# A change to a kernel

A Trainium2 kernel in raw Bass. Each change is traced through the code before it is run; then its result is given, and at the end why.

## The inputs

From the reference program:

~~~python
D_MODEL = 1024
BATCH = 1
SEQ = 512
DEPTH = 1
EPS = 1e-6
NEG_INF = -1e30
DN_HEADS = 4
DN_DK = 128
DN_DV = 128
DN_KEY_W = DN_HEADS * DN_DK
DN_VAL_W = DN_HEADS * DN_DV
DN_CONV = 4
DN_CHUNK = 64
N_DIR = 2
DA_GROUPS = ((128, 1), (512, 4), (2048, 16))
DA_HEADS = 4
DA_HD = 128
DA_W = len(DA_GROUPS) * DA_HEADS * DA_HD
RP_BUCKETS = 32
RP_MAX_DIST = 1024
PEER_HEADS = 8
PEER_NKEYS = 128
PEER_QDIM = 256
PEER_TOPK = 16
PEER_EXPERTS = PEER_NKEYS * PEER_NKEYS
PEER_TOKEN_BLOCK = 128
IN_WIDTHS = (DN_KEY_W, DN_KEY_W, DN_VAL_W, DN_VAL_W, N_DIR * DN_HEADS, N_DIR * DN_HEADS,
             DA_W, DA_W, DA_W, D_MODEL, D_MODEL)
DEPTH_2 = 2
GRID_W = 64
CTX_LEN = 256
HEAD_DIM = 64
GLA_HEADS = 4
NA_HEADS = 6
SWA_HEADS = 6
SWA_KV_HEADS = 2
GLA_W = GLA_HEADS * HEAD_DIM
NA_W = NA_HEADS * HEAD_DIM
SWA_W = SWA_HEADS * HEAD_DIM
SWA_KV_W = SWA_KV_HEADS * HEAD_DIM
MIX_WIDTH = GLA_W + NA_W + SWA_W
GLA_RANK = 16
GLA_TAU = 16.0
GLA_CHUNK = 64
NA_KH = 8
NA_KW = 16
def setup_inputs(seed=0):
    out = dict(first_inputs(seed))
    for name, value in second_inputs(seed + 1).items():
        if name != "x":
            out[name + "_2"] = value
    return out
def setup_inputs(seed=0):
    import zlib
    import numpy as np
    out = dict(_drawn_inputs(seed))
    spreads = {}
    factors = {'dn_out_norm': 3.353,
     'rel_bias': 2.728,
     'norm_final': 2.684,
     'norm_mix_2': 3.917,
     'norm_ffn_2': 2.669,
     'gla_wa2_f_2': 2.932,
     'gla_wa2_b_2': 2.67,
     'gla_norm_2': 7.765,
     'na_rpb_2': 8.0,
     'swa_sink_2': 8.0}
    for name, (base, spread) in spreads.items():
        noise = np.random.default_rng([zlib.crc32(name.encode()), seed]).standard_normal(out[name].shape)
        drawn = base * np.exp(spread * noise) if base else spread * noise
        out[name] = jnp.asarray(drawn.astype(out[name].dtype))
    for name, factor in factors.items():
        out[name] = (out[name] * factor).astype(out[name].dtype)
    return out
~~~

## The kernel

This version passes the check below. Parts that the changes do not touch are left out, as marked.

~~~python
import math
from contextlib import ExitStack, contextmanager
import concourse.bass as bass
import numpy as np
from concourse import mybir
from concourse.alu_op_type import AluOpType as ALU
F32 = mybir.dt.float32
F32R = mybir.dt.float32r
U32 = mybir.dt.uint32
ACT = mybir.ActivationFunctionType
AX = mybir.AxisListType
P = 128
BANK = 512
D = 1024
# ... lines 15 to 37 left out
FF_PARTS = (8, 8, 6)
RIGHT_EDGE = 8
H_X, H_SH, H_C, H_SHC, H_W = 0, T, T + 16, T + 16 + TC, T + 32 + TC
FULL, TOKENS = ((H_X, T), (H_C, TC + 2)), ((H_X, T // 2), (T // 2, T // 2 + 2))
TZ, TQ_GLA, TK_GLA, TV_GLA, TQ_SWA, TK_SWA, TQ_NA, TK_NA, TV_NA, TV_SWA, TG_GLA = \
    0, 1, 3, 5, 7, 10, 12, 15, 18, 21, 22
PROJ_TILES = 24
def da_reach(g):
    window, dil = DA_GROUPS[g]
# ... lines 47 to 65 stand in the diff
        def sb(name, shape, dt=F32):
            k.uid += 1
            return cx.enter_context(k.nc.sbuf_tensor(f"{name}_{k.uid}", shape, dt, side=side))
        yield sb
class Chain:
    def __init__(self, eng, sem):
        self.eng, self.sem, self.n = eng, sem, 0
    def mark(self, ins):
        ins.then_inc(self.sem, 1)
# ... lines 75 to 88 left out
            for dst, src in pairs:
                sp.dma_start(dst, src).then_inc(loaded, 16)
            sp.wait_ge(loaded, 16 * len(pairs))
def chunks_of(n):
    return [(c, min(BANK, n - c)) for c in range(0, n, BANK)]
class Ring:
    SLOTS = 4
    def __init__(self, k, cx, sb, width, slots):
        self.slots = slots
# ... lines 98 to 105 stand in the diff
def weight_ring(k, width=KD * P, slots=Ring.SLOTS):
    with ExitStack() as cx, buffers(k) as sb:
# ... lines 108 to 114 stand in the diff
    B = Ring.SLOTS // pieces if pieces < 4 else 2
    U = B * pieces
    rounds = tiles // B
    per_slot = U // Ring.SLOTS
    assert rounds * B == tiles and B * banks <= 8 and U % Ring.SLOTS == 0
    base = list(ring.filled)
    with stage(k, f"{name}_high", f"{name}_low", f"{name}_used", f"{name}_acted",
               f"{name}_evicted", f"{name}_own") as (block, high, low, used, acted, evicted, own):
        def turns(eng, turn):
# ... lines 124 to 128 left out
        def _(sp):
            def fetch(src, tile, u, j):
                s = j % Ring.SLOTS
                sp.dma_start(ring.raw[:, s, 0:src[j % len(src)].shape[2]],
                             src[j % len(src)][tile, :, :]).then_inc(ring.arrived[s], 16)
            def turn(i, first):
                for j in range(U):
                    if not (first and j < Ring.SLOTS):
                        sp.wait_ge(low, i * U + j - Ring.SLOTS + 1)
                    if not (first and ring.ahead and j < Ring.SLOTS):
# ... lines 139 to 144 left out
        def splitting(eng, i, j, first):
            s = j % Ring.SLOTS
            eng.wait_ge(ring.arrived[s], base[s] * 16 + (i * per_slot + j // Ring.SLOTS + 1) * 16)
            if not (first and j < 2):
                eng.wait_ge(used, i * U + j - 1)
            return w[j % pieces].shape[2]
        def evict_behind(i, j, first, evict):
            if j % pieces == 0 and not (first and j == 0):
                evict(i * B + j // pieces - 1, (j // pieces - 1) % B)
        @block.scalar
        def _(eng):
# ... lines 156 to 158 left out
            def turn(i, first):
                for j in range(U):
                    n = splitting(eng, i, j, first)
                    nc.scalar.activation(ring.hi[:, j % 2, 0:n], ring.raw[:, j % Ring.SLOTS, 0:n],
                                         ACT.Copy).then_inc(high, 1)
                    if act:
                        evict_behind(i, j, first, evict)
# ... lines 166 to 169 left out
        def _(eng):
            def evict(tile, slot):
# ... lines 172 to 175 left out
                dve(tile, slot, slot * banks, eng, own).then_inc(evicted, 1)
            def turn(i, first):
                for j in range(U):
                    n = w[j % pieces].shape[2]
                    eng.wait_ge(high, i * U + j + 1)
                    nc.vector.tensor_tensor(ring.lo[:, j % 2, 0:n], ring.raw[:, j % Ring.SLOTS, 0:n],
                                            ring.hi[:, j % 2, 0:n].bitcast(F32),
                                            ALU.subtract).then_inc(low, 1)
                    if dve:
                        evict_behind(i, j, first, evict)
# ... lines 186 to 189 left out
        def _(pe):
            def turn(i, first):
                for j in range(U):
                    slot = j // pieces
                    if j % pieces == 0 and not first:
# ... lines 195 to 214 left out
        ring.filled[s] = base[s] + rounds * per_slot
    ring.ahead = then is not None
class Part:
    def __init__(self, w, banks, slots, plan, act=None, dve=None, hold=0, on_pe=None, on_act=None,
                 on_dve=None, before=None, hooks_first=False, turn=0):
        self.w, self.banks, self.slots, self.plan = w, banks, slots, plan
        self.act, self.dve, self.hold = act, dve, hold
        self.on_pe, self.on_act, self.on_dve, self.hooks_first = on_pe, on_act, on_dve, hooks_first
        self.before, self.turn = before, turn
        self.tiles, self.pieces = w[0].shape[0], len(w)
def flow(k, name, ring, extra, make, on_sp=None):
    nc, ps = k.nc, k.ps
    names = ("high", "low", "used", "freed", "ready") + extra
    BURST = 3
    with stage(k, *[f"{name}_{n}" for n in names]) as (block, *sems):
        s = dict(zip(names, sems))
        parts = make(s)
        units, first, done = [], [], 0
        for part in parts:
            first.append(len(units))
# ... lines 235 to 239 left out
        for n in range(N + 1):
            if n and units[n - 1][2] == units[n - 1][0].pieces - 1:
                part, tile, _ = units[n - 1]
                waiting.append((part, tile, (tile + part.turn) % part.slots * part.banks, n - 1))
            while waiting and (n == N or len(due[n]) < BURST) and \
                    (n == N or n >= first[parts.index(waiting[0][0])] + waiting[0][0].hold):
                due[n].append(waiting.pop(0))
        def raw_of(n):
            part, tile, piece = units[n]
            return ring.raw[:, (n0 + n) % ring.slots, 0:part.w[piece].shape[2]]
        def local(n):
            return n - first[parts.index(units[n][0])]
# ... lines 252 to 257 left out
        def _(sp):
            for n, (part, tile, piece) in enumerate(units):
                if n >= ring.slots:
                    sp.wait_ge(s["low"], n - ring.slots + 1)
                sp.dma_start(raw_of(n), part.w[piece][tile, :, :])\
                    .then_inc(ring.arrived[(n0 + n) % ring.slots], 16)
# ... lines 264 to 266 left out
        def _(eng):
            for n in range(N + 1):
                if n < N:
                    part, tile, piece = units[n]
                    width = part.w[piece].shape[2]
                    eng.wait_ge(ring.arrived[(n0 + n) % ring.slots],
                                16 * ((n0 + n) // ring.slots + 1))
                    wait_from(eng, s["used"], n - 1)
                    nc.scalar.activation(ring.hi[:, n % 2, 0:width], raw_of(n), ACT.Copy)\
                        .then_inc(s["high"], 1)
# ... lines 277 to 285 left out
        def _(eng):
            for n in range(N + 1):
                if n < N:
                    part, tile, piece = units[n]
                    width = part.w[piece].shape[2]
                    eng.wait_ge(s["high"], n + 1)
                    nc.vector.tensor_tensor(ring.lo[:, n % 2, 0:width], raw_of(n),
                                            ring.hi[:, n % 2, 0:width].bitcast(F32),
                                            ALU.subtract).then_inc(s["low"], 1)
# ... lines 295 to 303 left out
        def _(pe):
            holder, begun, seen = {}, 0, 0
            for n, (part, tile, piece) in enumerate(units):
                bank0 = (tile + part.turn) % part.slots * part.banks
# ... lines 308 to 340 left out
def split(k, name, x, out, tiles, n):
    nc = k.nc
    hi, lo = out
    with stage(k, f"{name}_high", f"{name}_low") as (block, high, low):
        @block.scalar
        def _(act):
            for t in range(tiles):
                nc.scalar.activation(hi[:, t, 0:n], x[:, t, 0:n], ACT.Copy).then_inc(high, 1)
        @block.vector
        def _(dve):
            for t in range(tiles):
                dve.wait_ge(high, t + 1)
                nc.vector.tensor_tensor(lo[:, t, 0:n], x[:, t, 0:n], hi[:, t, 0:n].bitcast(F32),
                                        ALU.subtract).then_inc(low, 1)
            dve.wait_ge(low, tiles)
def rmsnorm(k, name, x, tiles, n, out, ones, denom, scale, shift=None, groups=None, parts=None,
            root=None, again=False):
    nc, ps = k.nc, k.ps
    groups = groups or [list(range(tiles))]
    order = [t for g in groups for t in g]
    spans = chunks_of(n)
    jobs = [(g, c0, cn) for g in groups for c0, cn in spans]
    paired = all(len(g) % 2 == 0 for g in groups)
    token_parts = [(0, 0, min(n, T))] + ([(1, T, n - T)] if n > T else [])
    with buffers(k) as sb, stage(k, f"{name}_squared", f"{name}_added", f"{name}_summed",
                                 f"{name}_meaned", f"{name}_rooted", f"{name}_scaled",
                                 f"{name}_own", f"{name}_high") as \
            (block, squared, added, summed, meaned, rooted, scaled, own, high):
        root = sb("root", [P, len(groups), n]) if root is None else root
        @block.scalar
        def _(act):
            if not again:
                for t in order:
                    nc.scalar.activation(out[:, t, 0:n], x[:, t, 0:n], ACT.Square)\
                        .then_inc(squared, 1)
                for j, (g, c0, cn) in enumerate(jobs):
                    r = root[:, groups.index(g), c0:c0 + cn]
                    act.wait_ge(meaned, j + 1)
                    nc.scalar.activation(r, r, ACT.Sqrt).then_inc(rooted, 1)
            if parts:
                for j, t in enumerate(order):
                    act.wait_ge(scaled, j + 1)
                    for part, c0, cn in token_parts:
                        last = nc.scalar.activation(parts[0][:, t, c0:c0 + cn],
                                                    out[:, t, c0:c0 + cn], ACT.Identity,
                                                    bias=shift(t, part) if shift else 0.0)
                    last.then_inc(high, 1)
        if not again:
            @block.tensor
            def _(pe):
                for j, (g, c0, cn) in enumerate(jobs):
                    before = sum(len(h) for h in groups[:groups.index(g)])
                    if j >= 8:
                        pe.wait_ge(meaned, j - 7)
                    step = 2 if paired else 1
                    for i in range(0, len(g), step):
                        if paired:
                            pe.wait_ge(added, (before + i) // 2 + 1)
                        else:
                            pe.wait_ge(squared, before + i + 1)
                        last = nc.tensor.matmul(ps[:, j % 8, 0:cn], ones, out[:, g[i], c0:c0 + cn],
                                                start=(i == 0), stop=(i + step == len(g)))
                    last.then_inc(summed, 1)
        if parts and not shift:
            @block.gpsimd
            def _(pool):
                for j, t in enumerate(order):
                    if j % 2:
                        pool.wait_ge(high, j + 1)
                        nc.gpsimd.tensor_tensor(parts[1][:, t, 0:n], out[:, t, 0:n],
                                                parts[0][:, t, 0:n].bitcast(F32), ALU.subtract)
        @block.vector
        def _(dve):
            if not again:
                if paired:
                    for i in range(0, len(order), 2):
                        a, b = (out[:, t, 0:n] for t in order[i:i + 2])
                        dve.wait_ge(squared, i + 2)
                        nc.vector.tensor_tensor(a, a, b, ALU.add).then_inc(added, 1)
                for j, (g, c0, cn) in enumerate(jobs):
                    dve.wait_ge(summed, j + 1)
                    nc.vector.tensor_scalar(root[:, groups.index(g), c0:c0 + cn], ps[:, j % 8, 0:cn],
                                            1.0 / denom, EPS, ALU.mult, ALU.add).then_inc(meaned, 1)
                for j, (g, c0, cn) in enumerate(jobs):
                    r = root[:, groups.index(g), c0:c0 + cn]
                    dve.wait_ge(rooted, j + 1)
                    nc.vector.reciprocal(r, r).then_inc(own, 1)
                dve.wait_ge(own, len(jobs))
            def low(j):
                t = order[j]
                if shift or j % 2 == 0:
                    dve.wait_ge(high, j + 1)
                    for part, c0, cn in token_parts:
                        o, hi = out[:, t, c0:c0 + cn], parts[0][:, t, c0:c0 + cn].bitcast(F32)
                        if shift:
                            nc.vector.scalar_tensor_tensor(parts[1][:, t, c0:c0 + cn], o,
                                                           shift(t, part), hi, ALU.add, ALU.subtract)
                        else:
                            nc.vector.tensor_tensor(parts[1][:, t, c0:c0 + cn], o, hi, ALU.subtract)
            for j, t in enumerate(order):
                which = next(i for i, g in enumerate(groups) if t in g)
# ... lines 442 to 445 left out
                last.then_inc(scaled, 1)
                if parts and j >= 2:
                    low(j - 2)
            if parts:
                for j in range(max(0, len(order) - 2), len(order)):
                    low(j)
def norm_split(k, name, x, n, scale, shift=None, parts=None, root=None, again=False):
    with buffers(k) as sb:
        room = sb("normed", [P, KD, n])
        rmsnorm(k, name, x, KD, n, room, k.ones, D, scale, shift, parts=parts, root=root,
                again=again)
def keep_warm(k, bank, n):
    for _ in range(n):
        k.nc.tensor.matmul(k.ps[:, bank, :], k.ones, k.square, start=True, stop=True)
def attention(k, name, units, dv, nseg, span):
# ... lines 461 to 476 left out
    with buffers(k) as sb, stage(k, f"{name}_scored", f"{name}_biased", f"{name}_probs",
                                 f"{name}_turned", f"{name}_evA", f"{name}_evD", f"{name}_summed",
                                 f"{name}_normed", f"{name}_oturned", f"{name}_odone",
                                 f"{name}_own") as \
            (block, scored, biased, probs, turned, kept_act, kept_dve, summed, normed, oturned, odone,
             own):
# ... lines 483 to 489 left out
        def columns(un):
            out, at = [], 0
            for seg in un["segs"]:
                out.append((at, *seg))
                at += seg[4].shape[-1]
            return out, at
        @block.tensor
        def _(pe):
# ... lines 498 to 502 left out
            for u in range(n_units + LAG + 2):
# ... lines 504 to 526 left out
                if 0 <= u - LAG - 1 < n_units:
# ... lines 528 to 535 left out
                    last.then_inc(summed, 1)
                if u >= LAG + 2 and (u - LAG - 2) % per == per - 1:
                    turn_output((u - LAG - 2) // per)
        def keep(eng, g, copy):
            v, j0, n = shared[g]
            eng.wait_ge(turned, g + 1)
            wait_from(eng, summed, v - 1)
# ... lines 543 to 568 left out
        def _(dve):
            chain = Chain(dve, own)
            for u in range(n_units + LAG + 1):
                if u < n_units:
# ... lines 573 to 581 left out
                    for i, (at, bank, c0, _, _, bias) in enumerate(cols):
                        n = bias.shape[-1]
                        last = nc.vector.tensor_tensor_reduce(
                            out=s_sb[:, u % (LAG + 1), at:at + n],
# ... lines 586 to 595 left out
                if u > LAG:
                    v = u - LAG - 1
                    dve.wait_ge(summed, v + 1)
# ... lines 599 to 604 left out
def dilated_attention(k, io, x, scale, out):
# ... lines 606 to 609 left out
    with buffers(k) as sb:
# ... lines 611 to 615 left out
        with buffers(k) as sb_x:
            xn = split_pair(sb_x, "xn", KD, T)
            norm_split(k, "norm_mix", x, T, scale, parts=xn, root=k.mix_root)
# ... lines 619 to 624 left out
            with buffers(k) as sb2, stage(k, "dv_w0", "dv_w1", "dv_bias", "dv_high", "dv_low",
# ... lines 626 to 631 left out
                arrived = (w0, w1)
                @block.sync
                def _(sp):
                    for u in range(PARTS * G):
                        wait_from(sp, low, u - 1)
                        g, part_no = divmod(u, PARTS)
                        sp.dma_start(raw[:, u % 2, :],
                                     io["w_dav"][g, :, part_no * HK * BANK:(part_no + 1) * HK * BANK])\
                            .then_inc(arrived[u % 2], 16)
# ... lines 641 to 664 left out
                def _(act):
                    for u in range(PARTS * G + 1):
                        if u < PARTS * G:
                            act.wait_ge(arrived[u % 2], 16 * (u // 2 + 1))
                            wait_from(act, products, (u - 1) * TB)
                            nc.scalar.activation(hi[:, u % 2, :], raw[:, u % 2, :], ACT.Copy)\
                                .then_inc(high, 1)
# ... lines 672 to 679 left out
                def _(dve):
                    for u in range(PARTS * G):
                        dve.wait_ge(high, u + 1)
# ... lines 683 to 686 left out
        for h in range(H):
            for n in range(TB):
                segs, vals = [], []
                for g in range(G):
                    lo, hi = max(0, n - reach[g]), min(TB, n + reach[g] + 1)
                    at = H * sum(spans[:g]) + h * spans[g] + (lo - n + reach[g]) * P
# ... lines 693 to 699 left out
def gated_delta(k, io, x, scale, out):
    nc, ps = k.nc, k.ps
    H, C = DN_HEADS, 3 * DN_HEADS
    LEFT = DN_CONV // 2
    PADDED = T + DN_CONV - 1
    with buffers(k) as sb:
# ... lines 706 to 717 left out
        with buffers(k) as sb2:
# ... lines 719 to 743 left out
            with buffers(k) as sb3, stage(k, "dn_conv_done", "dn_silu", "dn_own_dve",
# ... lines 745 to 761 left out
                def _(dve):
# ... lines 763 to 788 left out
                    nc.vector.tensor_tensor(tmp[:, 0, :, :], gates["decay_all"][:, :, :],
                                            gates["gcum"][:, :, :], ALU.subtract).then_inc(pre, 1)
# ... lines 791 to 825 left out
        with buffers(k) as sb2, stage(k, "l2_sq", "l2_sum", "l2_mean", "l2_root", "l2_inv",
# ... lines 827 to 831 left out
            def _(act):
                for c in range(2 * H):
                    nc.scalar.activation(sq[:, c, :], mixed[:, c, :], ACT.Square).then_inc(squared, 1)
                act.wait_ge(meaned, 1)
                nc.scalar.activation(root[:, :], root[:, :], ACT.Sqrt).then_inc(rooted, 1)
# ... lines 837 to 842 left out
            def _(pe):
                for c in range(2 * H):
                    pe.wait_ge(squared, c + 1)
# ... lines 846 to 849 left out
                last.then_inc(summed, 1)
# ... lines 851 to 866 left out
            def _(dve):
                dve.wait_ge(summed, 1)
                nc.vector.tensor_scalar(root[:, :], ps[:, 0, 0:2 * H * TB], EPS, None, ALU.add)\
                    .then_inc(meaned, 1)
                dve.wait_ge(rooted, 1)
# ... lines 872 to 927 left out
def delta_solve(k, mixed, k_tok, v_tok, gates, intra, q_dec, u_all, w_all):
# ... lines 929 to 933 left out
    with buffers(k) as sb:
# ... lines 935 to 950 left out
        for g0 in range(0, len(batches), G):
# ... lines 952 to 954 left out
            with stage(k, "ds_pre", "ds_diff", "ds_dec", "ds_own", "ds_strict", "ds_pool", "ds_c",
# ... lines 956 to 960 left out
                def _(pe):
# ... lines 962 to 1022 left out
                    for i, _ in group:
                        pe.wait_ge(joined, i + 1)
                        pe.wait_ge(pooled, i + 1)
# ... lines 1026 to 1033 left out
                def _(pool):
                    for i, (d, t) in group:
# ... lines 1036 to 1038 left out
                        nc.gpsimd.tensor_tensor(kbg[i], k_tok[:, t, :, :],
                                                per_head(gates["beta_eg"][:, t, rows]), ALU.mult)\
                            .then_inc(pooled, 1)
# ... lines 1042 to 1080 left out
                def _(dve):
# ... lines 1082 to 1103 left out
                    for lv in range(LEVELS - 1):
                        for i, _ in group:
                            if lv:
                                dve.wait_ge(z_ready, G * (lv - 1) + i + 1)
                                nc.vector.tensor_tensor(
                                    x[:, i, :, :], x[:, i, :, :],
                                    ps[:, 2 * i, :].rearrange("p (a b) -> p a b", a=H),
                                    ALU.subtract).then_inc(x_ready, 1)
# ... lines 1112 to 1123 left out
def delta_scan(k, gates, k_tok, intra, q_dec, u_all, w_all, out):
    nc, ps = k.nc, k.ps
    H = DN_HEADS
    with buffers(k) as sb, stage(k, "sc_w", "sc_v", "sc_out", "sc_state", "sc_kept", "sc_s",
# ... lines 1128 to 1168 left out
        def _(dve):
            for i, (n, d, t) in enumerate(steps):
# ... lines 1171 to 1173 left out
                if n:
                    dve.wait_ge(w_done, i - 1)
                    nc.vector.tensor_tensor(vn, u, ps[:, d, :], ALU.subtract).then_inc(v_new_ready, 1)
# ... lines 1177 to 1200 left out
def merge_branches(k, io, x, scale, o_dn, o_da):
    nc, ps = k.nc, k.ps
    H = DN_HEADS
    with buffers(k) as sb:
        merged = split_pair(sb, "merged", KD, T)
        with weight_ring(k) as ring, buffers(k) as sb2:
# ... lines 1207 to 1217 left out
            def dve(tile, s, b, eng, own):
                V = nc.vector
                V.tensor_tensor(part[:, s, 0, :], sig[:, s, 0, :], ps[:, b + 2, :], ALU.mult)
                V.tensor_tensor(part[:, s, 1, :], sig[:, s, 1, :], ps[:, b + 3, :], ALU.mult)\
                    .then_inc(own, 1)
                eng.wait_ge(own, tile * 3 + 1)
                V.tensor_tensor(part[:, s, 0, :], part[:, s, 0, :], part[:, s, 1, :], ALU.add)\
                    .then_inc(own, 1)
                eng.wait_ge(own, tile * 3 + 2)
                V.tensor_copy(merged[0][:, tile, :], part[:, s, 0, :]).then_inc(own, 1)
                eng.wait_ge(own, tile * 3 + 3)
# ... lines 1229 to 1239 left out
def experts(k, io, x, ctx, xn, mods, b_mod):
# ... lines 1241 to 1245 left out
    with buffers(k) as sb:
# ... lines 1247 to 1291 left out
        PER_ROOM, PIECES = BLOCK // SUB, 4
# ... lines 1293 to 1296 left out
        with stage(k, "ex_keys", "ex_cond", "ex_ctx", *[f"ex_w{s}" for s in range(RAW)],
# ... lines 1298 to 1304 left out
                (block, keys_in, cond_in, ctx_in, *sems):
            w_in, stored, gelu_at, mod_in = (sems[RAW * i:RAW * (i + 1)] for i in range(4))
            high, low, used, gelued, made, act_high, weighted, summed, own, \
                scored, kept, peaked, exped, chosen, turned, thick, \
                hot_ready, built, filled, room_stored0, room_stored1, \
                cond_ready, mod_used = sems[4 * RAW:]
# ... lines 1311 to 1395 left out
            def _(pe):
# ... lines 1397 to 1442 left out
                for e in range(P):
# ... lines 1444 to 1447 left out
                    for t, bank in enumerate(V_BANKS):
# ... lines 1449 to 1459 left out
                        if e == P - 1:
                            last.then_inc(summed, 1)
# ... lines 1462 to 1464 left out
            def _(act):
# ... lines 1466 to 1477 left out
                def fill_room(g):
                    block, at = divmod(g, PER_ROOM)
# ... lines 1480 to 1519 left out
            def _(dve):
# ... lines 1521 to 1544 left out
                def choose(t):
# ... lines 1546 to 1562 left out
                    V.tensor_tensor(cv[:, :, :], cv[:, :, :],
                                    total[:, :].unsqueeze(2).broadcast_to([P, PEER_HEADS, NK]),
                                    ALU.subtract).then_inc(peaked, 1)
# ... lines 1566 to 1630 left out
                for n in range(2 * P):
                    dve.wait_ge(high, n + 1)
# ... lines 1633 to 1643 left out
                    if n >= P:
                        e = n - P
                        dve.wait_ge(act_high, e + 1)
                        V.tensor_tensor(weighted_parts[:, 1, e % PARTS, :], gate_in[:, e % RAW, :],
                                        weighted_parts[:, 0, e % PARTS, :].bitcast(F32),
                                        ALU.subtract).then_inc(weighted, 1)
# ... lines 1650 to 1656 left out
                for t, bank in enumerate(V_BANKS):
                    dve.wait_ge(summed, t + 1)
# ... lines 1659 to 1683 left out
def linear_attention(k, io, layer, proj, y, n, ctx_out, q_in, k_in, k_end, v_tok, edges, in_chunk):
    nc, ps = k.nc, k.ps
    C = GLA_CHUNK
# ... lines 1687 to 1936 left out
        last = k.nc.tensor.matmul(k.ps[:, bank + t // TB, t % TB * P:(t % TB + 1) * P],
                                  col[:, t:t + 1].broadcast_to([P, P]), k.ident,
                                  start=True, stop=True)
# ... lines 1940 to 1942 left out
        last = k.nc.tensor.matmul(k.ps[:, bank, t:t + 1], sq[:, 0, t * P:(t + 1) * P],
                                  k.ones[:, 0:1], start=True, stop=True)
# ... lines 1945 to 1965 left out
    for at in ((H_SH, H_SHC) if n > T else (H_SH,)):
# ... lines 1967 to 1974 left out
def project(k, io, layer, x, h, proj, y, v_tok, edges, in_chunk, scale, mod, norms):
# ... lines 1976 to 1978 left out
    first = layer == 0
    n_q = TT if first else T
    q_chunks = FULL if first else TOKENS
    TILES, CHUNKS, C = TT // P, TT // GLA_CHUNK, GLA_CHUNK
# ... lines 1983 to 1992 left out
    order = [(0, 0), (1, 0), (0, 1), (1, 1)]
# ... lines 1994 to 2002 left out
    with weight_ring(k, slots=2) as ring, buffers(k) as sb:
# ... lines 2004 to 2009 left out
        def make(s):
            chains = []
            def build_act(act, i):
# ... lines 2013 to 2020 left out
                if i == 1:
                    for t in range(KD):
                        nc.scalar.activation(sq[:, t, :], x[:, t, :], ACT.Square)\
                            .then_inc(s["squared"], 1)
            def build_dve(dve, i):
                chain = chains[0]
                if i == 0:
# ... lines 2028 to 2040 left out
                    for t in range(KD):
# ... lines 2042 to 2046 left out
                        V.scalar_tensor_tensor(h[1][:, t, H_C:H_C + TC], x[:, t, T:TT],
                                               scale[:, 0, 0, t, 1:2],
                                               h[0][:, t, H_C:H_C + TC].bitcast(F32),
                                               ALU.mult, ALU.subtract).then_inc(s["ready"], 1)
                if i == 1:
                    for t in range(KD):
                        dve.wait_ge(s["squared"], t + 1)
# ... lines 2054 to 2061 left out
                    V.engine_nop().then_inc(s["added"], 1)
            def root_act(act, i):
                if i == (3 if first else 1):
                    act.wait_ge(s["meaned"], 1)
                    nc.scalar.activation(m1, m1, ACT.Sqrt).then_inc(s["rooted"], 1)
                    if first:
                        act.wait_ge(s["meaned"], 2)
                        nc.scalar.activation(m2[:, 0:TB], m2[:, 0:TB], ACT.Sqrt)\
                            .then_inc(s["rooted"], 1)
# ... lines 2071 to 2077 left out
            def root_dve(dve, i):
                chain = chains[0]
                if i == (3 if first else 1):
                    dve.wait_ge(s["summed"], 1)
                    V.tensor_scalar(m1, ps[:, 6, 0:TILES], 1.0 / D, EPS, ALU.mult, ALU.add)\
                        .then_inc(s["meaned"], 1)
                    dve.wait_ge(s["rooted"], 1)
# ... lines 2085 to 2092 left out
                    V.tensor_scalar(m2[:, 0:TB], t2[:, 0:TB], 1.0 / D, EPS, ALU.mult, ALU.add)\
                        .then_inc(s["meaned"], 1)
                    dve.wait_ge(s["rooted"], 2)
# ... lines 2096 to 2103 left out
            def root_pe(pe, i):
                if i == SUMS:
                    if first:
                        pe.wait_ge(s["added"], 1)
# ... lines 2108 to 2113 left out
                    last.then_inc(s["summed"], 1)
# ... lines 2115 to 2120 left out
            def decay_pe(pe, i):
                for o, (d, f) in enumerate(order):
                    r = d * FT + f
                    if i == z_at[o]:
                        if o == 0:
                            pe.wait_ge(s["root_1"] if first else s["root"], 1)
                            pe.wait_ge(s["scaled"], 1)
# ... lines 2128 to 2142 left out
                for f in range(FT):
                    if i == v_at[f]:
                        pe.wait_ge(s["scaled"], TV_GLA + f + 1)
# ... lines 2146 to 2152 left out
                for j, tiles in enumerate(pairs):
                    if i == rope_at[j]:
                        pe.wait_ge(s["rope_in"], 32)
                        pe.wait_ge(s["scaled"], tiles[-1] + 1)
# ... lines 2157 to 2162 left out
            def decay_dve(dve, i):
                chain = chains[0]
                for o, (d, f) in enumerate(order):
                    r = d * FT + f
                    ls, tp, cum = sets[o % 2]
                    if i == z_at[o] + 3:
                        dve.wait_ge(s["decayed"], o + 1)
                        dve.wait_ge(s["scaled"], TK_GLA + FT)
                        at = C - 1 if d == 0 else 0
# ... lines 2172 to 2183 left out
                for o, (d, f) in enumerate(order):
# ... lines 2185 to 2187 left out
                    if i == z_at[o] + 2:
# ... lines 2189 to 2194 left out
                        at = C - 1 if d == 0 else 0
                        V.tensor_tensor(ls.rearrange("p (c t) -> p c t", t=C),
                                        c[:, :, at:at + 1].broadcast_to([P, CHUNKS, C]), c,
                                        ALU.subtract).then_inc(s["cummed"], 1)
# ... lines 2199 to 2265 left out
            def evicts(t0, chunks, mul):
                n = TT if chunks is FULL else T
                def dve_evict(dve, tile, bank):
                    g = t0 + tile
                    dve.wait_ge(s["root"], 1)
                    wait_from(dve, s["scaled"], g - 1)
# ... lines 2272 to 2276 left out
                def act_evict(act, tile, bank):
# ... lines 2278 to 2282 left out
                    last.then_inc(s["scaled"], 1)
# ... lines 2284 to 2287 left out
            parts = []
# ... lines 2289 to 2297 left out
        def on_sp(sp, s, n):
# ... lines 2299 to 2303 left out
            if n == 8:
                sp.wait_ge(s["summed"], 1)
# ... lines 2306 to 2315 left out
def mix_and_ffn(k, io, layer, x, y, h, n, scale, mod, next_mod):
# ... lines 2317 to 2326 left out
    with weight_ring(k) as ring, buffers(k) as sb:
# ... lines 2328 to 2332 left out
        def make(s):
# ... lines 2334 to 2354 left out
            def norm_act(act, tile, freed, parts, which):
                act.wait_ge(s["freed"], freed + tile + 1)
                for part, c0, at, cn in parts:
                    nc.scalar.activation(h[0][:, tile, at:at + cn], x[:, tile, c0:c0 + cn],
                                         ACT.Identity, scale=which[:, tile, part:part + 1])
                nc.scalar.activation(sq[:, tile, 0:n], x[:, tile, 0:n], ACT.Square)\
                    .then_inc(s["squared"], 1)
            def norm_dve(dve, tile, nth, parts, which):
                for t in range(max(0, tile - 1), tile + 1 if tile == KD - 1 else tile):
                    dve.wait_ge(s["squared"], nth * KD + t + 1)
                    for part, c0, at, cn in parts:
                        last = V.scalar_tensor_tensor(
                            h[1][:, t, at:at + cn], x[:, t, c0:c0 + cn], which[:, t, part:part + 1],
                            h[0][:, t, at:at + cn].bitcast(F32), ALU.mult, ALU.subtract)
# ... lines 2369 to 2379 left out
            def up_pe(pe, i):
                if i == 0:
                    pe.wait_ge(s["sq"], ADDS)
                    sum_tokens(k, sq, TILES, 7).then_inc(s["summed"], 1)
# ... lines 2384 to 2389 left out
            def up_act(act, i):
                if i == 1:
                    act.wait_ge(s["meaned"], 1)
                    nc.scalar.activation(col[:, :], col[:, :], ACT.Sqrt).then_inc(s["rooted"], 1)
# ... lines 2394 to 2397 left out
            def up_dve(dve, i):
                if i == 1:
                    dve.wait_ge(s["summed"], 1)
                    V.tensor_scalar(col[:, :], ps[:, 7, 0:TILES], 1.0 / D, EPS, ALU.mult, ALU.add)\
                        .then_inc(s["meaned"], 1)
                    dve.wait_ge(s["rooted"], 1)
                    V.reciprocal(col[:, :], col[:, :]).then_inc(s["inverted"], 1)
            def up_evicts(p):
                base = sum(FF_PARTS[:p])
                def dve_evict(dve, tile, bank):
# ... lines 2408 to 2427 left out
                    V.tensor_tensor(act_parts[1][:, tile, :], u_tmp[:, g % 2, :],
                                    act_parts[0][:, tile, :].bitcast(F32), ALU.subtract)\
# ... lines 2430 to 2481 left out
        flow(k, f"ffn{layer}", ring, ("shift", "prep", "squared", "sq", "summed", "meaned", "rooted",
                                      "inverted", "spread", "root", "gate", "silu", "hidden",
                                      "hid_high"), make)
def finish(k, x, norm, out):
    nc, ps = k.nc, k.ps
    with buffers(k) as sb, stage(k, "fin_summed", "fin_meaned", "fin_rooted", "fin_inverted",
                                 "fin_spread", "fin_scaled", "fin_stored") as \
            (block, summed, meaned, rooted, inverted, spread, scaled, stored):
# ... lines 2490 to 2492 left out
        def _(pe):
            last = sum_tokens(k, k.squares, TB, 0)
            last.then_inc(summed, 1)
# ... lines 2496 to 2498 left out
        def _(act):
            act.wait_ge(meaned, 1)
            nc.scalar.activation(col[:, :], col[:, :], ACT.Sqrt).then_inc(rooted, 1)
        @block.vector
        def _(dve):
            dve.wait_ge(summed, 1)
            nc.vector.tensor_scalar(col[:, :], ps[:, 0, 0:TB], 1.0 / D, EPS, ALU.mult, ALU.add)\
                .then_inc(meaned, 1)
            dve.wait_ge(rooted, 1)
            nc.vector.reciprocal(col[:, :], col[:, :]).then_inc(inverted, 1)
            dve.wait_ge(spread, 1)
            for t in range(KD):
                nc.vector.scalar_tensor_tensor(xo[:, t, :], x[:, t, 0:T], norm[:, t:t + 1],
                                               ps[:, 1, :], ALU.mult, ALU.mult).then_inc(scaled, 1)
        @block.sync
        def _(sp):
            for t in range(KD):
                sp.wait_ge(scaled, t + 1)
                sp.dma_start(out[:, t, :], xo[:, t, :]).then_inc(stored, 16)
            sp.wait_ge(stored, 16 * KD)
def diffusion(k, io, x, norms, out):
    with buffers(k, "right") as edge, buffers(k) as sb:
# ... lines 2521 to 2525 left out
        right = kept.enter_context(buffers(k, "right"))
        h = split_pair(right, "h_0", KD, H_W)
        for layer in range(LAYERS):
# ... lines 2529 to 2543 left out
                k.dump(f"ygla{layer}", y[:, 0:2, :])
                window_attentions(k, io, layer, proj, y, ctx_out)
                k.dump(f"y{layer}", y[:, :, :])
            kept = ExitStack()
            right = kept.enter_context(buffers(k, "right"))
            h = split_pair(right, f"h_{layer + 1}", KD, H_W)
            next_mod = k.mods[:, (layer + 1) * 6 * KD:(layer + 2) * 6 * KD, :] if ctx_out else None
            mix_and_ffn(k, io, layer, x, y, h, n, scale, mod, next_mod)
        kept.close()
# ... lines 2553 to 2559 stand in the diff
        def dump(name, ap):
            if debug is None:
                return
            dst = nc.dram_tensor("dbg_" + name, ap.shape, F32, kind="ExternalOutput").ap()
            debug.append(name)
            load(k, "dump", [(dst, ap)])
        k.dump = dump
        square = sb("square", [P, 4, P])
        norms = sb("norms", [P, 3 + 2 * LAYERS + 1, KD])
# ... lines 2569 to 2580 left out
        k.zeroed, k.landed, *k.gate_at, zero_made = (
            cx.enter_context(nc.semaphore(n)) for n in (
# ... lines 2583 to 2607 left out
                k.joins = [[tri[:, d, 1 + lv, :] for lv in range(7)] for d in range(2)]
                gated_delta(k, io, xt, norm_mix, o_dn)
            dump("o_dn", o_dn[:, :, :])
            merge_branches(k, io, xt, norm_mix, o_dn, o_da)
            dump("h1", xt)
        with buffers(k) as sb2:
            xn = split_pair(sb2, "xn_ffn", KD, T)
            norm_split(k, "norm_ffn", xt, T, lambda t, part: norms[:, 1, t:t + 1], parts=xn)
            experts(k, io, xt, x[:, :, T:TT], xn, mods, b_mod)
# ... lines 2617 to 2622 stand in the diff
                                .reshape(o // P, P, i))
def columns_of(v):
    return v.reshape(-1, P).T
def t5_bucket(rel):
    half = RP_BUCKETS // 2
    max_exact = half // 2
    n = np.abs(rel)
    large = max_exact + (np.log(np.maximum(n, 1) / max_exact) / math.log(RP_MAX_DIST / max_exact)
                         * (half - max_exact)).astype(np.int64)
    large = np.minimum(large, half - 1)
    return np.where(rel > 0, half, 0) + np.where(n < max_exact, n, large)
def shape_constants():
# ... lines 2635 to 2640 left out
    for d in range(2):
        tri[:, d, 0, :] = (j <= i) if d == 0 else (j >= i)
        for lv in range(7):
            s = 1 << lv
            same = i // (2 * s) == j // (2 * s)
            first, second = (j, i) if d == 0 else (i, j)
            tri[:, d, 1 + lv, :] = same & (first // s % 2 == 0) & (second // s % 2 == 1)
# ... lines 2648 to 2667 left out
def lay_out(a):
# ... lines 2669 to 2678 left out
    KW = DN_HEADS * P
    at = np.cumsum([0, KW, KW, KW, KW, 8, 8, 1536, 1536, 1536, D, D])
    cut = [w[:, at[i]:at[i + 1]] for i in range(11)]
# ... lines 2682 to 2709 left out
    for w in a["w_in_2"]:
        at = np.cumsum([0, 256, 256, 256, 256, 16, 16, 384, 384, 384, 384, 128, 128])
        q, kk, v, g, zf, zb, nq, nk, nv, sq, sk, sv = (w[:, at[i]:at[i + 1]] for i in range(12))
# ... lines 2713 to 2720 left out
    at = 0
    for p, n in enumerate(FF_PARTS):
        io[f"w_down{p}"] = np.stack([tiles_of(w[at * P:(at + n) * P]) for w in a["w_down_2"]])
        at += n
# ... lines 2725 to 2760 left out
~~~

## The check

Each version is built for the chip and then run in the instruction-level simulator with its race detector on. The run must end, and the outputs must be finite and agree with the reference within bounds. A version can fail by a data race, a semaphore race, a deadlock, NaN or inf, wrong values, a read of memory that it has not written, or a refusal by the build. The simulator fills memory that was never written with NaN and refuses most reads of bytes that still belong to an earlier tile. The race detector takes semaphore waits and drains, with what follows from them, as order. Queue order serves between TensorE's matmuls and transposes, except in the row-tile case below; on another engine it does not order a compute instruction's write after an earlier compute instruction's read, whatever the distance. It also counts as data races, when nothing orders them, two engines on one PSUM bank and 32-partition quadrant, reads included; two matmuls from different row tiles of one tiling mode into one bank and quadrant; and two Pool instructions in which different Q7 cores both read or both write the same 16 partitions, the cores being counted from each operand's start partition. A wait on an engine's compute instruction covers its earlier compute instructions. Most reads of SBUF or PSUM bytes last written under another tensor's name are refused, padding included.

## Change 1, to the kernel above

~~~diff
--- before.py
+++ after.py
@@ -47,19 +47,37 @@
     return min(TB - 1, -(-(window // (2 * dil) * dil) // P))
 class Kit:
     pass
-def clear(k, sems):
-    nums = sorted(s.num for s in sems)
-    while nums:
-        n = next((i for i in range(1, len(nums)) if nums[i] != nums[0] + i), len(nums))
-        k.nc.all_engine_barrier(sems_to_clear=range(nums[0], nums[0] + n))
-        nums = nums[n:]
+class Numbers:
+    STAGES, RINGS = 132, 12
+    def __init__(self, nc):
+        self.nc = nc
+        free = sorted(nc.free_semaphores)
+        want = self.STAGES + self.RINGS
+        first = next(n for n in free[::-1] if set(range(n, n + want)) <= set(free))
+        self.first, self.last = first, first + self.STAGES
+        self.at, self.ring_at = self.first, self.last
+        self.ring_last = self.last + self.RINGS
+    def take(self, n):
+        if self.at + n > self.last:
+            self.nc.all_engine_barrier(sems_to_clear=range(self.first, self.at))
+            self.at = self.first
+        self.at += n
+        return range(self.at - n, self.at)
+    def take_ring(self, n):
+        if self.ring_at + n > self.ring_last:
+            self.nc.all_engine_barrier(sems_to_clear=range(self.last, self.ring_at))
+            self.ring_at = self.last
+        self.ring_at += n
+        return range(self.ring_at - n, self.ring_at)
+    def clear_rest(self):
+        self.nc.all_engine_barrier(sems_to_clear=range(self.first, self.ring_last))
 @contextmanager
 def stage(k, *names):
     with ExitStack() as cx:
-        sems = [cx.enter_context(k.nc.semaphore(n)) for n in names]
+        sems = [cx.enter_context(k.nc.semaphore(n, num=num))
+                for n, num in zip(names, k.numbers.take(len(names)))]
         with k.nc.Block(no_gpsimd_drain=True) as block:
             yield (block, *sems)
-        clear(k, sems)
 @contextmanager
 def buffers(k, side="left"):
     with ExitStack() as cx:
@@ -98,8 +116,8 @@
         self.raw = sb("w_raw", [P, slots, width])
         self.hi = sb("w_hi", [P, 2, width], F32R)
         self.lo = sb("w_lo", [P, 2, width], F32R)
-        self.arrived = [cx.enter_context(k.nc.semaphore(f"w_arrived{s}_{k.uid}"))
-                        for s in range(slots)]
+        self.arrived = [cx.enter_context(k.nc.semaphore(f"w_arrived{s}_{k.uid}", num=num))
+                        for s, num in enumerate(k.numbers.take_ring(slots))]
         self.filled = [0] * slots
         self.ahead, self.loads = False, 0
 @contextmanager
@@ -108,7 +126,6 @@
         ring = Ring(k, cx, sb, width, slots)
         yield ring
         assert not ring.ahead
-        clear(k, ring.arrived)
 def gemm(k, name, ring, w, banks, plan, act=None, dve=None, then=None, pool=None):
     nc, ps = k.nc, k.ps
     tiles, pieces = w[0].shape[0], len(w)
@@ -2553,7 +2570,7 @@
         finish(k, x, norms[:, 3 + 2 * LAYERS, :], out)
 def build(nc, io, out, debug=None):
     k = Kit()
-    k.nc, k.uid = nc, 0
+    k.nc, k.uid, k.numbers = nc, 0, Numbers(nc)
     with ExitStack() as cx:
         k.ps = cx.enter_context(nc.psum_tensor("psum", [P, 8, BANK], F32))
         sb = cx.enter_context(buffers(k))
@@ -2617,6 +2634,7 @@
             dump("h2", xt)
         k.mods = mods
         diffusion(k, io, x, norms, out)
+        k.numbers.clear_rest()
 def tiles_of(w):
     i, o = w.shape
     return np.ascontiguousarray(w.reshape(i // P, P, o // P, P).transpose(2, 1, 0, 3)
~~~

### Trace

1. Hunks in order.
   - `clear` is removed and `Numbers` is added: 132 stage numbers and 12 ring numbers, with cursors `at` and `ring_at`.
   - `stage` takes its semaphores by number and loses `clear(k, sems)` after its Block.
   - `Ring` takes `arrived` by number from the ring range, and `weight_ring` loses `clear(k, ring.arrived)`.
   - `build` makes `Numbers(nc)` first and calls `clear_rest()` after `diffusion`.
   - No buffer, PSUM bank, shape or compute operand changes.

2. Choice of the range. `want = 132 + 12 = 144`. `free[::-1]` walks the free numbers from the top, so `first` is the highest number from which 144 consecutive ones are free. The chip has 256 semaphores per NeuronCore, so 144 leaves room below if the reserved ones are not scattered. `next(...)` has no default and would raise if no such run existed. The free list is not printed. Arithmetic alone gives no refusal.

3. Can an unnumbered semaphore land inside the range? `k.zeroed, k.landed, *k.gate_at, zero_made` are made with `nc.semaphore(n)` after `Numbers(nc)`, and `Numbers` does not remove its numbers from the free set. If the builder hands out low numbers first, they stay below `first`. If it hands out high ones, a later `semaphore(n, num=num)` meets a number already held. The allocator's order is not printed. Choosing the top of the list fits an allocator that starts low, and no printed line contradicts that.

4. `take` by hand. Let `first = F`, `last = F+132`.
   - A first stage of 8 names, such as `rmsnorm`, asks `F+8 > F+132`, which is false. `at` becomes F+8 and the return is `range(F, F+8)`.
   - A middle stage of 11 names, such as `attention`, at F+60 gives `range(F+60, F+71)`.
   - At F+125 with 11 names, F+136 > F+132, so `range(F, F+125)` is cleared, `at = F`, and the return is `range(F, F+11)`.
   
   Numbers F+125 to F+131 have not been handed out since the last clear, so they are still zero. No reused number carries a count.

5. Does any one stage need more than 132? The largest printed one is `experts`: 3 names plus `4 * RAW` plus 23. That exceeds 132 only for RAW above 26. `RAW` is left out, but each slot also needs an SBUF buffer, so such a value is implausible. `zip(names, take(len(names)))` has equal lengths, so every name gets a semaphore.

6. Does a wrap clear a number still in use? `take` runs while the context list of a new stage is built, before `nc.Block`. The previous stage's Block is closed by then, and the printed stages do not nest. In `load`, `sp.wait_ge(loaded, 16 * len(pairs))` consumes the DMA counts. In `finish`, `sp.wait_ge(stored, 16 * KD)` does so. The earlier version cleared the same semaphores right after each Block, so a clear at a later barrier comes no earlier relative to any increment.

7. Rings. A ring lives across several stages, and `gemm` counts from `base = list(ring.filled)`, `flow` from `n0`, so its counts must survive them. A stage wrap clears only `range(self.first, self.at)`, and `at` never exceeds `self.last`, where ring numbers begin. Three rings of 4 give L..L+3, L+4..L+7 and L+8..L+11. A fourth asks L+16 > L+12, clears L..L+11 and restarts. A ring of 2 slots (`slots=2` in `project`) fits the same arithmetic. `self.filled = [0] * slots` matches a cleared count.

8. Could a ring wrap hit a living ring? Printed uses are `with weight_ring(k) as ring` in `merge_branches`, `project` and `mix_and_ffn`, each in its own function. A prefetch left outstanding at exit is excluded by `assert not ring.ahead`. `ring.arrived` is waited by ScalarE before each activation, so all fills are consumed before the ring closes. Ring uses in left-out lines cannot be checked.

9. Waits that went with the removed block. `clear` issued an `all_engine_barrier` after every stage, in addition to whatever the Block's end does. Which order did only that barrier supply? Some stages end on unmarked instructions. The `low(j)` writes of `rmsnorm` on VectorE carry no `then_inc`, and its Pool body issues `nc.gpsimd.tensor_tensor(parts[1][:, t, 0:n], ...)` with no increment, after `pool.wait_ge(high, j + 1)`. In `norm_mix` j = 7 is the last Pool write, and a later stage's matmuls read that half of `xn`.

10. That order now rests on the Block's own exit. `no_gpsimd_drain=True` names the Pool drain as the part skipped, which implies that the exit drains the other engines and joins them; VectorE's tail is then covered. For the Pool tail it is open. If the exit still includes a barrier that waits for Pool's completed work, the tail is covered too. If Pool merely signals from its sequencer, the write to `parts[1]` would be unordered with TensorE's read and with reuse of the `normed` room. The PSUM notes of the Trainium skill warn that a sequencer-only increment does not signal completion. The Trainium skill does not say what this Block's exit emits, and no printed line settles it.

11. Other Pool work in the printed part. `delta_solve` marks `kbg` with `pooled`, and the tensor engine waits `pe.wait_ge(pooled, i + 1)`, so that is ordered by semaphore. The unmarked tail in `rmsnorm` is the exposed case.

12. End of the kernel. `clear_rest` clears `range(self.first, self.ring_last)`, all 144 numbers, after `finish` has waited for its stores. The range is contiguous and covers every numbered semaphore used since the last wraps. A second execution starts from zero for these.

13. Weighing. The numbering arithmetic, the wraps, the separation of rings from stages and the final clear all close. Waits inside each stage are unchanged and start from zero counts. The riskiest access is TensorE's read of `parts[1]` after the unmarked Pool write; only the exit of `k.nc.Block(no_gpsimd_drain=True)` can close it. A data race there is the leading way to fail, ahead of a number collision refused at build. Nothing printed shows that exit to be insufficient, so the forecast leans towards a pass with real doubt.

Verdict before the run: it passes the check (chance of passing: 60 in 100).

### Result

The version failed with a data race.

~~~text
RaceCondition: Single-core race (core 0)
WRITE(w_raw_15) without proper synchronization with prior op READ(normed_14) which is Pool instruction #6, but this WRITE is only synchronized with Pool instructions through #4. The current op is SDMA packets on HWDGE queue of SP (qSPDynamicHW) engines 0,1,2,3,4,5,6,7,8,9,10,11,12,13,14,15 (#5 on engine 0).
Prior Instruction I-115 :  PL TensorTensor wait:S[norm_mix_high]>=2 out=[dt.float32r@xn_lo_13_set+512:[[4096, 128], [1, 512]]] in=[dt.float32@normed_14_set+512:[[4096, 128], [1, 512]], dt.float32@xn_hi_12_set+512:[[4096, 128], [1, 512]]] op=AluOpType.subtract 
Current Instruction I-174 :  SP DMACopy out=[dt.float32@w_raw_15_set:[[4096, 128], [1, 1024]]] in=[dt.float32@in_w_da_set:[[1024, 128], [1, 1024]]] queue=qSPDynamicHW mode=Copy oob_is_err=True cce_op=AluOpType.bypass single_packet=False ant_dge_precooked=True  update:S[w_arrived0_17]+=16
~~~

## Trying a fix

Step 10 found it: the Pool tail in `norm_mix` and the reused `normed` room. I-115, Pool #6, reads `normed_14`; I-174's DMA into `w_raw_15` is ordered only through Pool #4. Restoring the drain at the Block's exit covers left-out Pool bodies too.

~~~diff
--- before.py
+++ after.py
@@ -77,5 +77,5 @@
         sems = [cx.enter_context(k.nc.semaphore(n, num=num))
                 for n, num in zip(names, k.numbers.take(len(names)))]
-        with k.nc.Block(no_gpsimd_drain=True) as block:
+        with k.nc.Block() as block:
             yield (block, *sems)
 @contextmanager
~~~

Without the flag the exit should drain Pool as it drains the other engines, so both the read of `normed` and the write of `parts[1]` finish before the next stage starts. Semaphore numbers, counts and buffer space stay as they are. The exit's code is not printed, so its Pool drain rests on the flag's name; a second fault in number reuse could also show. A pass is likely. Chance of passing: 79 in 100.

The patched version passed the check.

The pass confirms that the default exit orders Pool's work; the patched version was not run on a chip. The patch cures the fault but over-orders: every stage's exit now drains Pool, also where no later access needs it. "Restoring the drain" is wrong: the first kernel already had `no_gpsimd_drain=True`, and the change removed `clear`'s barrier. That left-out Pool bodies needed covering was a guess; the numbering is kept.

## Why change 1 failed

An access that nobody awaits needs some completion order before its buffer is reused, and an exit that skips Pool's drain gave none here; the message and the code show this. Before the change, `clear(k, sems)` followed each Block, and its `all_engine_barrier(sems_to_clear=...)` supplied it. The Trainium skill's PSUM page says a trailing sequencer increment does not signal completion, so a chip could overwrite `normed` under a late Pool read; not run.

The trace in hindsight. Step 10 reached the exact place and left it open: "If the exit still includes a barrier that waits for Pool's completed work, the tail is covered too." Step 13 then resolved that doubt toward a pass with "Nothing printed shows that exit to be insufficient". The printed `no_gpsimd_drain=True`, an unincremented Pool instruction and the deleted `clear(k, sems)` together showed that no visible completion order was left.

Step 13 also named TensorE's read of `parts[1]` as the riskiest access. The reported pair is Pool's read of `normed` against an SP load into `w_raw`; step 10 had mentioned reuse of that room without following the next writer. Step 9 rightly saw that the Pool body has no increment, but it followed only the `j = 7` write onward, and step 11 called only the unmarked tail exposed. That was too narrow, since I-115 is the `j = 1` instruction.

Step 6 judged the removed barrier only by when counts are cleared, and that part stands. Step 9 rightly asked about its second role, ordering work across engines, but steps 10 and 13 did not conclude that Pool's share of that order was lost. The number collision refused at build that step 13 feared did not occur: this version ran far enough to race, and the patched version keeps the same numbering and passes.

To carry over. When a change removes an all-engine barrier after a Block opened with `no_gpsimd_drain=True`, list every Pool instruction in it without an awaited increment, and follow both its outputs and its input buffers to their next reader or writer, DMA loads into reused SBUF included.
